# A change to a kernel

A Trainium2 kernel in raw Bass. Each change is traced through the code before it is run; then its result is given, and at the end why.

## The inputs

From the reference program:

~~~python
D_MODEL = 1024
BATCH = 1
SEQ = 128
DEPTH = 4
DEC_BATCH = 1
DEC_SEQ = 256
PAST_LEN = 128
GRID_W = 64
N_MIXERS = 3
N_GMLP_LAYERS = (DEPTH + 2) // 3
N_SSD_LAYERS = (DEPTH + 1) // 3
N_HGRN_LAYERS = DEPTH // 3
ALPHA = (2.0 * DEPTH) ** 0.25
BETA = (8.0 * DEPTH) ** -0.25
LN_EPS = 1e-5
GMLP_CHUNK = 128
GMLP_WIDTH = 2 * D_MODEL
GMLP_GROUPS = 8
GMLP_GROUP_DIM = GMLP_WIDTH // GMLP_GROUPS
SSD_INNER = 2 * D_MODEL
SSD_HEADDIM = 64
SSD_HEADS = SSD_INNER // SSD_HEADDIM
SSD_GROUPS = 4
SSD_STATE = 128
SSD_CONV = 3
SSD_CHUNK = 128
SSD_CONV_DIM = SSD_INNER + 2 * SSD_GROUPS * SSD_STATE
SSD_IN_DIM = SSD_INNER + SSD_CONV_DIM + 2 * SSD_HEADS
HGRN_HEADS = 8
HGRN_KDIM = 128
HGRN_VDIM = D_MODEL // HGRN_HEADS
HGRN_KW = HGRN_HEADS * HGRN_KDIM
HGRN_VW = HGRN_HEADS * HGRN_VDIM
HGRN_CHUNK = 64
HGRN_IN_DIM = 3 * HGRN_KW + 2 * HGRN_VW
N_EXPERTS = 16
N_EXPERT_GROUPS = 4
EXPERTS_PER_GROUP = N_EXPERTS // N_EXPERT_GROUPS
TOP_K = 2
D_EXPERT = 256
~~~

## The kernel

This version passes the check below. Parts that the changes do not touch are left out, as marked.

~~~python
import math
from contextlib import ExitStack
import concourse.bass as bass
import numpy as np
from concourse import mybir
F32 = mybir.dt.float32
F32R = mybir.dt.float32r
U32 = mybir.dt.uint32
I32 = mybir.dt.int32
BF16 = mybir.dt.bfloat16
ALU = mybir.AluOpType
ACT = mybir.ActivationFunctionType
AX = mybir.AxisListType
P = 128
# ... lines 15 to 18 left out
NT = T // P
# ... lines 20 to 24 left out
NE, NG, EG = 16, 4, 4
DE = 256
SH, SP_, SG_, SN = 32, 64, 4, 128
SI = SH * SP_
SSD_IN = 2 * SI + 2 * SG_ * SN + 2 * SH
HH = 8
LEVELS = 7
BIG = 1e30
SUB = 1024
RAW = 4
RING = 8
SPL = 4
MODC = 6 * D // 256
MOD_GROUP = MODC // 6
# ... lines 39 to 55 left out
def moe_order(l):
    mods, order = moe_mods(l), []
    for s in range(STEPS):
        order += [("A", s), ("B", s)] + ([("M", mods[s])] if s in mods else []) + ([("D", s - 1)] if s else [])
# ... lines 60 to 96 left out
    slots, fills, before, held, count, narrow, i = [], [], [], {}, [0] * RING, 0, 0
# ... lines 98 to 117 left out
    def link(self, ins):
        self.n += 1
        ins.then_inc(self.sem, 1)
        self.eng.wait_ge(self.sem, self.n)
def trunk(nc, A, O):
# ... lines 123 to 135 left out
    with ctx:
# ... lines 137 to 169 left out
        def ar(name, shape, dt=F32, kb=0.0):
            return at(name, shape, dt, AR + int(kb * KB))
# ... lines 172 to 222 left out
        xs = ar("xs", [P, 16, T], F32, 0)
        syh = ar("syh", [P, 16, T], F32R, 24)
        syl = ar("syl", [P, 16, T], F32R, 48)
# ... lines 226 to 234 stand in the diff
        dend = ar("dend", [P, NT, 64], F32, 76.25)
        edec = ar("edec", [P, NT, 64], F32, 77)
        ea = ar("ea", [P, 64], F32, 77.75)
        se = [ar("se0", [P, 2, 4, P], F32, 78), ar("se1", [P, 2, 4, P], F32, 67.5)]
        sce = [ar("sce0", [P, 2, 4, P], F32, 82), yr("sce1", [P, 2, 4, P], F32, 8)]
        swt = ar("swt", [P, 4, P], F32, 86)
# ... lines 241 to 250 left out
        dtw = ar("dtw", [P, 6, NT * 64], F32, 82)
# ... lines 252 to 274 left out
        ps = ctx.enter_context(nc.psum_tensor("ps", [P, 8, 512], F32))
        def bank(b):
            return ps[:, b, 0:T]
        raw_in = [sem(f"raw_in{i}") for i in range(RING)]
        hst_out = [sem(f"hst_out{d}") for d in range(2)]
        names = """cols_in x_in consts_set hi_ready lo_ready sub_done w_sub wq_ready mac_step pe_mod_used mod_row mod_summed mod_read cond_ready
            h32_ready hh_ready hl_ready y_ready mean_done diff_ready sq_ready sq_added var_done std_ready norm_ready x_ready
            v_evac v_norm u_evac rows_done rows_read mix_done a_ready s32_ready sh_ready sl_ready gmlp_in
            router_in router_done route_ready const_in below_set iota_ready tok_done thi_ready tlo_ready
            group_ready rank_done slot_ready spread_ready gid_ready cw_ready cws_done cws_ready dslot_ready srow_done srow_ready
# ... lines 285 to 291 stand in the diff
            hms_done hstd rr_ready bc_done g_evac hg_act gated hon_ready hoh_ready hol_ready hmask_set conv_pad st_out edec_ready lb_act lb_vec""".split()
        S = {n: sem(n) for n in names}
        block = ctx.enter_context(nc.Block())
        def c_(name, i, n=1):
            return cols[:, COL[name] + i:COL[name] + i + n]
        @block.sync
        def _(sp):
            def load(c, src):
                p = held_before[c]
                if p is None:
                    if slot_of[c] >= RAW:
                        sp.wait_ge(S["sub_done"], nth[2 * c])
                elif chunk_rows[p] > 0:
                    sp.wait_ge(S["sub_done"], nth[2 * p] + 2)
                elif chunk_rows[p] == -2:
                    sp.wait_ge(S["pe_mod_used"], pe_mod_at.index(p) + 1)
                elif chunk_rows[p] == 0:
                    sp.wait_ge(S["mac_step"], 4 * (mod_at.index(p) + 1))
                else:
                    sp.wait_ge(S["moe_used"], used[p])
                fill(c, src)
            def fill(c, src):
                dst = ring[:, slot_of[c], :].rearrange("p (k n) -> p k n", k=src.shape[1])
                sp.dma_start(dst, src).then_inc(raw_in[slot_of[c]], 16)
# ... lines 316 to 328 left out
            sp.dma_start(cols[:, :], A["cols"]).then_inc(S["cols_in"], 16)
            mview = [A["w_mod"][l].rearrange("(q k p) (g n) -> g q p k n", p=P, k=2, n=D) for l in range(DEPTH)]
            for j in range(START_MODS):
                load_mod(0, j // 2 + MOD_GROUP * (j % 2))
                if j == 3:
                    sp.dma_start(x[:, :, :], A["x_t"]).then_inc(S["x_in"], 16)
                    sp.dma_start(h32[:, :, 0:LS], A["pos_t"]).then_inc(S["x_in"], 16)
                    sp.dma_start(ident[:, :], A["masks"][:, 0:P]).then_inc(S["x_in"], 16)
                    sp.dma_start(le0[:, :], A["masks"][:, P:2 * P]).then_inc(S["const_in"], 16)
                    sp.dma_start(wrt[:, :, :], A["w_router"].rearrange("(k p) e -> p k e", p=P)).then_inc(S["router_in"], 16)
            for l in range(DEPTH):
                kind = ("gmlp", "ssd", "hgrn")[l % 3]
                if kind == "gmlp":
                    g = l // 3
                    win = v8(A["gmlp_w_in"][g])
                    if l:
                        for c in range(EARLY):
                            load(places[l, "v"][c], win[8 + c])
                        sp.wait_ge(S["hl_ready"], 8 * (l + 1))
                    sp.dma_start(gws[:, :, :], A["gmlp_ws"][g]).then_inc(S["gmlp_in"], 16)
                    sp.dma_start(gbs[:, :, :], A["gmlp_bs"][g:g + 1, :].partition_broadcast(P)).then_inc(S["gmlp_in"], 16)
# ... lines 350 to 354 left out
                    run_out(l, v16(A["gmlp_w_out"][g]))
                elif kind == "ssd":
                    w = A["ssd_w_in"][0]
                    run((l, "dt"), 0, 1, v8(w[:, SSD_IN - 256:SSD_IN]))
                    wx = v8(w[:, SI:2 * SI + 2 * SG_ * SN])
# ... lines 360 to 366 stand in the diff
                    for g in range(SG_):
                        if g:
                            sp.wait_ge(S["y_read"], 6 * g)
                        else:
                            sp.wait_ge(S["acs_done"], 2)
                        sp.dma_start(s0[:, :, :], A["s_ssd"][:, :, g * 512:(g + 1) * 512].rearrange("d n c -> n d c")).then_inc(S["s0_in"], 16)
                        if g in (1, 2):
                            run((l, "z"), 2 * g + 2, 2 * g + 4, z)
                    run_out(l, v16(A["ssd_w_out"][0]))
                else:
                    w = v8(A["hgrn_w_in"][0])
                    run((l, "q"), 0, EARLY, w)
                    sp.wait_ge(S["hl_ready"], 8 * (l + 1))
                    sp.dma_start(lvl[:, :, :], A["levels"]).then_inc(S["hgrn_in"], 16)
                    sp.dma_start(hs0[:, :, :, :], A["s_hgrn"]).then_inc(S["hgrn_in"], 16)
# ... lines 382 to 388 left out
                    run_out(l, v8(A["hgrn_w_out"][0]))
                gu_ = A["moe_w_gu"][l].rearrange("e (c k p) n -> e c p k n", p=P, c=2)
                dn = A["moe_w_down"][l].rearrange("e (k p) n -> e p k n", p=P)
                first = {}
                for what, j in moe_order(l):
# ... lines 394 to 397 left out
                    if w >= NG and not first:
                        sp.wait_ge(S["gid_ready"], l + 1)
                        for i in range(NW - NG):
                            first[NG + i] = sp.value_load(gidx[0:1, i:i + 1], min_val=0, max_val=NE - EG)
                    one = slice(w * EG + e, w * EG + e + 1) if w < NG else bass.ds(first[w] + e, 1)
                    load(places[l, what][j], dn[one][0] if what == "D" else gu_[one][0][int(what == "B")])
            sp.wait_ge(S["x_ready"], 8 * (2 * DEPTH + 1))
            sp.dma_start(O["y_t"], x[:, :, :]).then_inc(S["out_done"], 16)
            sp.wait_ge(S["out_done"], 16)
            sp.wait_ge(S["st_out"], 16 * 2 * SG_)
            for d in range(2):
                sp.wait_ge(hst_out[d], 16 * HH)
# ... lines 410 to 422 left out
        def act_ssd(act, l, feed):
            for j in range(24):
                s = sb((l, "xs"), j)
                if j == 0:
                    feed(sb((l, "dt")) + 3)
                    act.wait_ge(S["dt_vec"], 1)
                    act.activation(dtw[:, 2, :], dtw[:, 1, :], ACT.Exp).then_inc(S["dt_act"], 1)
                    act.activation(ea[:, :], c_("alog", 0, 64), ACT.Exp).then_inc(S["dt_act"], 1)
                    act.wait_ge(S["dt_vec"], 2)
                    act.activation(dtw[:, 4, :], dtw[:, 3, :], ACT.Ln).then_inc(S["dt_act"], 1)
                    act.wait_ge(S["dt_vec"], 4)
                    act.activation(dend[:, :, :], dend[:, :, :], ACT.Exp).then_inc(S["dt_act"], 1)
                    act.activation(edec[:, :, :], ps[:, 5, 0:NT * 64].rearrange("p (t h) -> p t h", t=NT),
                                   ACT.Exp).then_inc(S["dt_act"], 1)
                    act.wait_ge(S["conv_pad"], 1)
                feed(s + 3)
                act.wait_ge(S["sub_done"], nth[s] + 1)
                if j >= 2:
                    act.wait_ge(S["conv_ready"], j - 1)
                act.activation(stg[:, j % 2, 1:LC + 1], ps[:, j % 4, 0:LC], ACT.Copy)
                act.activation(stg[:, j % 2, LC + 3:T + 3], ps[:, j % 4, LC:T], ACT.Copy).then_inc(S["stage_ready"], 1)
# ... lines 444 to 449 left out
            for n in range(15):
                act.wait_ge(S["xpose_done"], n + 1)
                t, g = divmod(n, 5)
# ... lines 453 to 460 stand in the diff
                    act.wait_ge(S["stout_read"], 2 * g + d + 1)
                    act.dma_start(O["n_ssd"][d][:, g * 512:(g + 1) * 512],
# ... lines 463 to 470 stand in the diff
                        elif u % 6 == 3:
                            act.wait_ge(S["st_done"], 4 * g + 4)
                        else:
                            act.wait_ge(S["ydone"], u - 1)
                        act.activation(sce[u % 2][:, :, :, :].rearrange("p d r n -> p d (r n)"),
                                       ps[:, 2 * (u % 2):2 * (u % 2) + 2, :], ACT.Exp).then_inc(S["ce_exp"], 1)
# ... lines 477 to 481 left out
            for j in range(17):
                if j % 2 == 0 and j < 8:
                    feed(sb((l, "z"), SCAN_Z + j // 2) + 3)
                if j % 2 == 0 and 2 <= j < 10:
# ... lines 486 to 489 left out
                    act.activation(szt[:, f % 2, :], bank(f % 4), ACT.Silu).then_inc(S["z_act"], 1)
                if j:
# ... lines 492 to 496 left out
                    act.activation(syh[:, j - 1, :], sgy[:, (j - 1) % 2, :], ACT.Copy).then_inc(S["syh_ready"], 1)
            feed(sb((l, "out")) + 3)
            act.wait_ge(S["rms_done"], 16)
            act.activation(srr[:, :], bank(6), ACT.Sqrt, bias=eps[:, 0:1], scale=0.5).then_inc(S["rms_std"], 1)
            for m in range(8):
                feed(sb((l, "out"), 2 * m + 2) + 3)
        def pool_ssd(pool, l, feed):
            pool.memset(stg[:, :, :], 0.0).then_inc(S["conv_pad"], 1)
            feed(sb((l, "z")) + 3)
            for u in range(24):
                if (u % 6) // 2:
                    t, g = (u % 6) // 2, u // 6
                    n = sum(1 for v in range(u) if (v % 6) // 2)
                    pool.wait_ge(S["ce_exp"], n + 1)
                    e = sce[u % 2][:, :, :, :].rearrange("p d r n -> p (d r) n")
                    pool.tensor_tensor(e, e,
                                       bc[:, 4 + g, toks(t)].unsqueeze(1).to_broadcast([P, 8, P]), ALU.mult).then_inc(S["ce_ready"], 1)
                if z_of(u) is not None:
                    feed(sb((l, "z"), z_of(u)) + 3)
            for j in range(16):
                feed(sb((l, "z"), min(SCAN_Z + j // 2, 15)) + 3)
                pool.wait_ge(S["syh_ready"], j + 1)
                pool.tensor_tensor(syl[:, j, :], sgy[:, j % 2, :], syh[:, j, :].bitcast(F32), ALU.subtract).then_inc(S["syl_ready"], 1)
        def pe_ssd(pe, l, claim, release, full, by_token, out_tiles, product, row_blocks, full_block):
            s = sb((l, "dt"))
            pe.wait_ge(S["lo_ready"], nth[s] + 2)
            claim(4, "dt_vec", 1)
# ... lines 524 to 532 left out
            for j in range(2):
                pe.wait_ge(S["lo_ready"], nth[sb((l, "xs"), j)] + 1)
                claim(j, "stage_ready", j + 1)
                first.append((j, full_block(sb((l, "xs"), j), bank(j)), 1))
            row_blocks(l, *first)
            for j in range(24):
                s = sb((l, "xs"), j)
                pe.wait_ge(S["lo_ready"], nth[s] + 1)
                if j >= 2:
                    claim(j % 4, "stage_ready", j + 1)
# ... lines 543 to 549 stand in the diff
                        for d in range(2):
                            c = t * 64 + d * 32
                            ins = pe.matmul(ps[:, 4, c:c + 32], tri[:, d, :], dta[:, t, d * 32:(d + 1) * 32], start=True, stop=True)
                    ins.then_inc(S["acs_done"], 1)
                    pe.matmul(ps[:, 5, 0:NT * 64], ones[:, :], dta[:, :, :].rearrange("p t h -> p (t h)"), start=True,
                              stop=True).then_inc(S["acs_done"], 1)
            pe.wait_ge(S["dt_act"], 5)
# ... lines 557 to 563 left out
                ins.then_inc(S["xpose_done"], 1)
            pe.wait_ge(S["xbc_ready"], 24)
            def seg(u):
                t, h0 = (u % 6) // 2, (u // 6) * 8 + (u % 2) * 4
# ... lines 568 to 574 stand in the diff
                    for r in range(4):
                        ins = pe.matmul(ps[:, 2 * (u % 2) + d, r * P:(r + 1) * P],
                                        dta[:, t, d * 32 + h0 + r:d * 32 + h0 + r + 1].to_broadcast([P, P]), tri[:, d, :],
                                        start=True, stop=True)
                ins.then_inc(S["seg_done"], 1)
            def z_half(f, part):
# ... lines 581 to 584 left out
                for k in range(4 * part, 4 * part + 4):
                    w = slice(k * P, (k + 1) * P)
                    ins = product(bank(4 + f % 2), whi[:, nth[s] % SPL, w], wlo[:, nth[s] % SPL, w], hh[:, k, :], hl[:, k, :],
# ... lines 588 to 590 left out
            for g in range(SG_):
                claim(6 + g % 2, "cb_read", g + 1)
                if g:
                    pe.wait_ge(S["w_ready"], 6 * g)
                for t in range(NT):
                    ins = pe.matmul(ps[:, 6 + g % 2, toks(t)], bc[:, g, toks(t)], bc[:, 4 + g, toks(t)], start=True, stop=True)
                ins.then_inc(S["cb_done"], 1)
                for j, (t, d) in enumerate(STATES):
                    pe.wait_ge(S["xdd_ready"], 4 * g + j + 1)
                    if j < 2:
                        claim(4 + j, "stout_read", 2 * g + j + 1)
                    else:
                        claim(2 + j, "s1_ready", 2 * g + j - 1)
                    pe.matmul(ps[:, 4 + j % 2, :], bt[:, t, g * SN:(g + 1) * SN], xdd[:, j % 2, :], start=True,
                              stop=True).then_inc(S["st_done"], 1)
# ... lines 606 to 608 left out
                for u in range(6 * g, 6 * g + 6):
# ... lines 610 to 614 left out
                    pe.wait_ge(S["cb_read"], g + 1)
                    pe.wait_ge(S["w_ready"], u + 1)
                    if t:
                        n = sum(1 for v in range(u) if (v % 6) // 2)
                        pe.wait_ge(S["ce_ready"], n + 1)
                        pe.wait_ge(S["s1_ready"], 2 * g + 2)
                    claim(6 + u % 2, "y_read", u + 1)
                    for r in range(4):
                        o = ps[64 * (r % 2):64 * (r % 2) + 64, 6 + u % 2, (r // 2) * P:(r // 2 + 1) * P]
                        hc = slice((4 * q + r) * SP_, (4 * q + r + 1) * SP_)
                        ins = pe.matmul(o, xt[:, t, g * 512 + hc.start:g * 512 + hc.stop], swt[:, r, :], start=True, stop=(t == 0))
# ... lines 626 to 628 left out
                    ins.then_inc(S["ydone"], 1)
                    if z_of(u) is not None:
                        z_half(z_of(u), 1)
            for b in range(4):
                release[b] = (S["w_ready"], 24)
            def squares(j):
                pe.wait_ge(S["gsq_ready"], j + 1)
                pe.matmul(bank(6), mean_d[:, :], ssq[:, j % 2, :], start=(j == 0),
                          stop=(j == 15)).then_inc(S["rms_done"], 1)
            claim(6, "rms_std", 1)
            for j in range(16):
                if j % 2 == 0 and j < 8:
# ... lines 641 to 644 left out
                    full(s, bank(f % 4), hh, hl)
# ... lines 646 to 650 left out
        def dve_ssd(dve, l, link, start_residual, residual, out_chunk_mods, mod_take):
            w3 = lambda n: dtw[:, n, :].rearrange("p (t h) -> p t h", t=NT)
            dve.wait_ge(S["sub_done"], nth[sb((l, "dt"))] + 2)
            link(dve.tensor_tensor(w3(0), ps[:, 4, 0:NT * 64].rearrange("p (t h) -> p t h", t=NT),
                                   c_("dtb", 0, 64).unsqueeze(1).to_broadcast([P, NT, 64]), ALU.add))
            link(dve.tensor_scalar(dtw[:, 1, :], dtw[:, 0, :], -1.0, None, ALU.mult))
            dve.tensor_tensor(dtw[:, 1, :], dtw[:, 1, :], dtw[:, 0, :], ALU.min).then_inc(S["dt_vec"], 1)
            dve.wait_ge(S["dt_act"], 1)
            dve.tensor_scalar(dtw[:, 3, :], dtw[:, 2, :], 1.0, None, ALU.add).then_inc(S["dt_vec"], 1)
            dve.wait_ge(S["dt_vec"], 2)
            link(dve.tensor_scalar(dtw[:, 5, :], dtw[:, 3, :], -1.0, None, ALU.add))
            link(dve.tensor_tensor(dtw[:, 5, :], dtw[:, 2, :], dtw[:, 5, :], ALU.subtract))
            link(dve.reciprocal(dtw[:, 1, :], dtw[:, 3, :]))
            link(dve.tensor_tensor(dtw[:, 5, :], dtw[:, 5, :], dtw[:, 1, :], ALU.mult))
            dve.wait_ge(S["dt_act"], 3)
            link(dve.tensor_tensor(dtw[:, 5, :], dtw[:, 5, :], dtw[:, 4, :], ALU.add))
            link(dve.scalar_tensor_tensor(out=dt[:, :, :], in0=w3(0), scalar=0.0, in1=w3(5), op0=ALU.max, op1=ALU.add))
            dve.scalar_tensor_tensor(out=dta[:, :, :], in0=dt[:, :, :], scalar=-1.0,
                                     in1=ea[:, :].unsqueeze(1).to_broadcast([P, NT, 64]), op0=ALU.mult,
                                     op1=ALU.mult).then_inc(S["dt_vec"], 1)
            dve.wait_ge(S["acs_done"], 2)
            link(dve.tensor_copy(acs[:, :, :].rearrange("p t h -> p (t h)"), ps[:, 4, 0:NT * 64]))
            dve.tensor_tensor(dend[:, :, :].rearrange("p t h -> p (t h)"), ps[:, 5, 0:NT * 64],
                              acs[:, :, :].rearrange("p t h -> p (t h)"), ALU.subtract).then_inc(S["dt_vec"], 1)
            dve.wait_ge(S["dt_act"], 4)
            link(dve.tensor_tensor(dend[:, :, :], dend[:, :, :], dt[:, :, :], ALU.mult))
            for j in range(24):
                dve.wait_ge(S["stage_ready"], j + 1)
                if j >= 2:
                    dve.wait_ge(S["xbc_ready"], j - 1)
                a, n = ctm[:, j % 2, 0:T + 2], T + 2
                link(dve.tensor_scalar(a, stg[:, j % 2, 0:n], c_("convw", j), c_("convb", j), ALU.mult, ALU.add))
                link(dve.scalar_tensor_tensor(out=a, in0=stg[:, j % 2, 1:n + 1], scalar=c_("convw", 24 + j), in1=a, op0=ALU.mult, op1=ALU.add))
                dve.scalar_tensor_tensor(out=a, in0=stg[:, j % 2, 2:n + 2], scalar=c_("convw", 48 + j), in1=a, op0=ALU.mult,
# ... lines 685 to 701 stand in the diff
                for i in range(2):
                    f = 4 * g + 2 * q + i
                    ins = dve.scalar_tensor_tensor(out=xs[:, f, toks(t)], in0=xs[:, f, toks(t)], scalar=c_("dskip", f),
                                                   in1=ps[:, 6 + u % 2, i * P:(i + 1) * P], op0=ALU.mult, op1=ALU.add)
                ins.then_inc(S["y_read"], 1)
            dve.wait_ge(S["xpose_read"], 15)
            for g in range(SG_):
                if g:
                    y_out(6 * g - 1)
                for j, (t, d) in enumerate(STATES):
                    if 4 * g + j >= 2:
                        dve.wait_ge(S["st_done"], 4 * g + j - 1)
                    dve.tensor_tensor(by_head(xdd[:, j % 2, :]), by_head(xt[:, t, g * 512:(g + 1) * 512]), heads(dend, t, d, g),
                                      ALU.mult).then_inc(S["xdd_ready"], 1)
                dve.wait_ge(S["s0_in"], 16 * (g + 1))
                for j in (2, 3):
                    t, d = STATES[j]
# ... lines 719 to 744 stand in the diff
                        f = z_pair(u)
                        dve.wait_ge(S["z_act"], f + 2)
                        dve.wait_ge(S["y_read"], 6 * g)
                        dve.tensor_tensor(xs[:, f:f + 2, :], xs[:, f:f + 2, :], ps[:, 4:6, 0:T], ALU.mult).then_inc(S["gz_ready"], 2)
            y_out(23)
            dve.wait_ge(S["y_read"], 24)
# ... lines 751 to 763 left out
            for m in range(KD):
                out_chunk_mods(l, m, 1)
                dve.wait_ge(S["sub_done"], nth[sb((l, "out"), 2 * m + 1)] + 1)
                link(dve.tensor_tensor(sout[:, m % 2, :], bank(m % 4), srr[:, :], ALU.mult))
# ... lines 768 to 770 left out
        def act_hgrn(act, l, feed):
            feed(sb((l, "q")) + 3)
            act.wait_ge(S["lb_vec"], 1)
            act.activation(lbt2[:, 0:64], lbt2[:, 0:64], ACT.Exp).then_inc(S["lb_act"], 1)
            for j in range(8):
# ... lines 776 to 778 left out
                act.activation(hq[:, j, :], bank(j % 4), ACT.Copy).then_inc(S["q_evac"], 1)
            for j in range(16):
# ... lines 781 to 783 left out
                act.activation(hk[:, j // 8, j % 8, :], bank(j % 4), ACT.Sigmoid).then_inc(S["f_act"], 1)
            for c in range(4):
# ... lines 786 to 788 left out
                for t in range(NT):
                    ins = act.activation(hv[:, t, c * 256:(c + 1) * 256], ps[:, 3 * (c % 2) + t, 0:256], ACT.Copy)
                ins.then_inc(S["vi_evac"], 1)
                if c < 2:
                    act.wait_ge(S["k_ready"], 8 * (c + 1))
                    act.activation(hf[:, c, :, :], hf[:, c, :, :], ACT.Ln).then_inc(S["f_ln"], 1)
            feed(sb((l, "g")) + 3)
            def head_over(h):
                act.wait_ge(S["o_done"], h + 1)
                act.activation(hq[:, h, :], bank(2), ACT.Copy)
                act.activation(hk[:, 1, h, :], bank(2), ACT.Square).then_inc(S["o_read"], 1)
            def key_decay(h, i):
# ... lines 801 to 805 left out
                act.activation(hkh[:, n % 2, :], hf[:, d, h, toks(t)], ACT.Exp, scale=-1.0,
                               bias=hf[:, d, h, last:last + 1]).then_inc(S["kh_exp"], 1)
            def state_decay(h):
                for j in (2, 3):
# ... lines 810 to 813 left out
                    act.activation(hed[:, d:d + 1], hf[:, d, h, last:last + 1], ACT.Exp).then_inc(S["edec_ready"], 1)
            def state_out(h, j):
# ... lines 816 to 818 left out
                act.activation(hsto[j][:, :], ps[:, 6 + j, 0:P], ACT.Copy).then_inc(S["stout_read"], 1)
                act.wait_ge(S["stout_read"], 2 * SG_ + 2 * h + j + 1)
# ... lines 821 to 825 left out
            for h in range(HH):
                more = h + 1 < HH
                for j in range(LEVELS):
# ... lines 829 to 832 left out
                    act.activation(uw[:, :, :], uw[:, :, :], ACT.Exp).then_inc(S["u_exp"], 1)
                    if j == 0:
                        if h:
                            act.wait_ge(S["sub_done"], nth[sb((l, "g"), h - 1)] + 1)
                            act.activation(hf[:, 0, h - 1, :], bank(GATE_BANK), ACT.Copy).then_inc(S["g_evac"], 1)
# ... lines 838 to 840 left out
                    if j == 2:
                        if h:
                            head_over(h - 1)
                        act.activation(hqe[:, :, :], hf[:, :, h, LC:T], ACT.Exp).then_inc(S["qe_exp"], 1)
# ... lines 845 to 852 left out
            act.activation(hrt[:, :, :], ps[:, 2, SUM_COL:SUM_COL + NT * HH].rearrange("p (t h) -> p t h", h=HH), ACT.Sqrt, bias=eps[:, 0:1],
                           scale=1.0 / P).then_inc(S["hstd"], 1)
            act.wait_ge(S["sub_done"], nth[sb((l, "g"), HH - 1)] + 1)
            act.activation(hf[:, 0, HH - 1, :], bank(GATE_BANK), ACT.Silu).then_inc(S["hg_act"], 1)
            for d in range(2):
                act.wait_ge(hst_out[d], 16 * HH)
            for j in range(HH):
                act.wait_ge(S["hon_ready"], j + 1)
                act.activation(hoh[:, j, :], hon[:, j % 2, :], ACT.Copy).then_inc(S["hoh_ready"], 1)
# ... lines 862 to 878 left out
        def border(h, j, rev=False):
# ... lines 880 to 882 left out
            return a.unsqueeze(3).to_broadcast([P, T // (2 << j), 2, 1 << j])
# ... lines 884 to 887 left out
        def pool_hgrn(pool, l, feed):
# ... lines 889 to 894 left out
            def decay(n):
# ... lines 896 to 900 left out
                pool.tensor_tensor(out, crossed(h, j), border(h, j, True), ALU.subtract).then_inc(S["w_sub"], 1)
            decay(0)
            for n in range(LEVELS * HH):
# ... lines 904 to 909 left out
                if j == 4:
                    pool.wait_ge(S["qe_exp"], h + 1)
                    pool.tensor_tensor(hqe[:, :, :], hqe[:, :, :], hq[:, h, LC:T].unsqueeze(1).to_broadcast([P, 2, LS]),
# ... lines 913 to 915 left out
            for j in range(8):
                pool.wait_ge(S["hoh_ready"], j + 1)
                pool.tensor_tensor(hol[:, j, :], hon[:, j % 2, :], hoh[:, j, :].bitcast(F32), ALU.subtract).then_inc(S["hol_ready"], 1)
        def pe_hgrn(pe, l, claim, release, full, by_token, out_tiles, mod_sum, product, row_blocks, full_block):
            first = []
            for part, n, name in (("q", 8, "q_evac"), ("f", 16, "f_act")):
                for j in range(n):
# ... lines 923 to 925 left out
                    if part == "q" and j < 4:
                        first.append((max(0, j - 1), full_block(s, bank(j)), 1))
# ... lines 928 to 969 left out
            def state(h, i):
                n, (t, d) = 4 * h + i, STATES[i]
                pe.wait_ge(S["khT_read"], n + 1)
                if i >= 2:
                    pe.wait_ge(S["stout_read"], 2 * SG_ + 2 * h + i - 1)
# ... lines 975 to 1033 left out
        def dve_hgrn(dve, l, link, start_residual, residual, out_chunk_mods, mod_take, mod_chunk):
# ... lines 1035 to 1085 left out
            def produce(g):
                h, j = divmod(g, HL)
                if j:
# ... lines 1089 to 1091 left out
                    dve.tensor_tensor(out, border(h, j - 1), paired(hf_flat, h, j - 1), ALU.subtract).then_inc(S["u_sub"], 1)
# ... lines 1093 to 1178 left out
        def _(act):
            fed = [0]
            def high(n):
                s0 = order_of[n]
                split_waits(act, n)
                act.activation(split_sub(whi, s0), raw_sub(s0), ACT.Copy).then_inc(S["hi_ready"], 1)
# ... lines 1185 to 1189 left out
            def layer_norm(q, last=False):
# ... lines 1191 to 1194 left out
                act.activation(std[:, :], bank(5), ACT.Sqrt, bias=eps[:, 0:1]).then_inc(S["std_ready"], 1)
# ... lines 1196 to 1198 left out
                for k in range(KD):
                    act.wait_ge(S["norm_ready"], 8 * q + k + 1)
                    act.activation(x[:, k, :], y[:, k, :], ACT.Identity, scale=c_("lng", (2 * l + w) * 8 + k),
                                   bias=c_("lnb", (2 * l + w) * 8 + k)).then_inc(S["x_ready"], 1)
                    if w and not last:
                        act.wait_ge(S["h32_ready"], 8 * (q + 1) + k + 1)
                        act.activation(hh[:, k, :], h32[:, k, :], ACT.Copy).then_inc(S["hh_ready"], 1)
            def gmlp(l):
# ... lines 1207 to 1214 left out
                for t in range(NT):
                    act.wait_ge(S["gstat_done"], 3 * u + t + 1)
                    act.activation(grs[:, t, 0:1], gmv[:, t, 1:2], ACT.Sqrt, bias=eps[:, 0:1]).then_inc(S["gstd_done"], 1)
                def product_high(j):
                    act.wait_ge(S["s32_ready"], 16 * u + j + 1)
                    act.activation(gsh[:, j, :], gs32[:, j % 2, :], ACT.Copy).then_inc(S["sh_ready"], 1)
                for j in range(16):
# ... lines 1222 to 1226 left out
                    act.activation(gu[:, j % 4, :], bank(j % 4), ACT.Gelu).then_inc(S["u_evac"], 1)
# ... lines 1228 to 1234 left out
            def experts(l):
                n0 = STEPS * l
                def tokens_high(i):
                    act.wait_ge(S["tok_done"], 6 * l + i + 1)
                    act.activation(thi[:, i % NT, (i // NT) * 512:(i // NT) * 512 + 512], ps[:, i % 4, :], ACT.Copy).then_inc(S["thi_ready"], 1)
                def hidden_over(s):
# ... lines 1241 to 1243 left out
                    act.activation(hidt[:, s % 2, :, :].rearrange("p a n -> p (a n)"), ps[:, 2, (s % 2) * DE:(s % 2 + 1) * DE],
                                   ACT.Copy).then_inc(S["hidt_ready"], 1)
                def window_high(w):
                    act.wait_ge(S["moe_used"], used[places[l, "D"][EG * w + EG - 1]])
                    for h in range(2):
                        act.activation(ohi[:, w, 512 * h:512 * h + 512], ps[:, OUT_BANKS[w % 2][h], :], ACT.Copy).then_inc(S["ohi_ready"], 1)
# ... lines 1250 to 1253 left out
                for k in range(KD):
                    act.wait_ge(S["gather_done"], 16 * l + 2 * k + 1)
                    act.activation(xg[:, 0:NG, k, :], ps[:, 2 * (k % 2), :].rearrange("p (w n) -> p w n", n=P), ACT.Copy).then_inc(S["xg_ready"], 1)
                    act.wait_ge(S["gather_done"], 16 * l + 2 * k + 2)
                    act.activation(xg[:, NG:NW, k, :], ps[:, 2 * (k % 2) + 1, 0:(NW - NG) * P].rearrange("p (w n) -> p w n", n=P),
                                   ACT.Copy).then_inc(S["xg_ready"], 1)
# ... lines 1260 to 1277 left out
            for k in range(KD):
                act.wait_ge(S["h32_ready"], k + 1)
                act.activation(hh[:, k, :], h32[:, k, :], ACT.Copy).then_inc(S["hh_ready"], 1)
# ... lines 1281 to 1288 left out
                feed(sb((l, "A")) + 3)
# ... lines 1290 to 1294 left out
        def _(pool):
            fed = [0]
            def low(n):
                s0 = order_of[n]
                pool.wait_ge(S["hi_ready"], n + 1)
                pool.tensor_tensor(split_sub(wlo, s0), raw_sub(s0), split_sub(whi, s0).bitcast(F32),
                                   ALU.subtract).then_inc(S["lo_ready"], 1)
# ... lines 1302 to 1306 left out
            def hidden_low(n):
                for k in range(KD):
                    pool.wait_ge(S["hh_ready"], 8 * n + k + 1)
                    pool.tensor_tensor(hl[:, k, :], h32[:, k, :], hh[:, k, :].bitcast(F32),
                                       ALU.subtract).then_inc(S["hl_ready"], 1)
            def gmlp(l):
                u = l // 3
                for j in range(16):
                    feed(min(sb((l, "u"), j) + 6, sb((l, "u"), 15) + 3))
                    pool.wait_ge(S["sh_ready"], 16 * u + j + 1)
                    pool.tensor_tensor(gsl[:, j, :], gs32[:, j % 2, :], gsh[:, j, :].bitcast(F32),
                                       ALU.subtract).then_inc(S["sl_ready"], 1)
# ... lines 1319 to 1334 left out
            pool.tensor_tensor(below[:, :], le0[:, :], ident[:, :], ALU.subtract).then_inc(S["below_set"], 1)
# ... lines 1336 to 1342 left out
                feed(sb((l, "A")) + 3)
# ... lines 1344 to 1348 left out
        def _(pe):
# ... lines 1350 to 1497 left out
            def experts(l):
# ... lines 1499 to 1549 left out
                pe.matmul(bank(6), ones[:, :], dslot[:, :, :].rearrange("p t n -> p (t n)"), start=True, stop=True).then_inc(S["srow_done"], 1)
# ... lines 1551 to 1629 left out
        def _(dve):
# ... lines 1631 to 1651 left out
            def mod_take(group):
                l, g = divmod(group, 6)
                dve.wait_ge(S["mod_summed"], group + 1)
                dve.tensor_tensor(mods[:, l % 2, 8 * g:8 * g + 8, :], ps[:, 7, 0:16].rearrange("p (j c) -> p j c", c=2),
                                  c_("bmod", 48 * l + 8 * g, 8).unsqueeze(2).to_broadcast([P, 8, 2]), ALU.add).then_inc(S["mod_read"], 1)
# ... lines 1657 to 1674 left out
            def layer_norm(q, last=False):
# ... lines 1676 to 1679 left out
                for j in range(4):
                    dve.tensor_tensor(y[:, 2 * j:2 * j + 2, :], y[:, 2 * j:2 * j + 2, :],
                                      bank(6).unsqueeze(1).to_broadcast([P, 2, T]), ALU.subtract).then_inc(S["diff_ready"], 1)
# ... lines 1683 to 1705 left out
            def gmlp(l):
# ... lines 1707 to 1712 left out
                for t in range(NT):
# ... lines 1714 to 1717 left out
                    dve.bn_aggr(gmv[:, t, :], gst[:, t, :, :]).then_inc(S["gstat_done"], 1)
                for t in range(NT):
                    dve.wait_ge(S["gstd_done"], 3 * u + t + 1)
# ... lines 1721 to 1751 left out
            def route(l):
# ... lines 1753 to 1796 left out
                dve.tensor_tensor(dslot[:, :, :], ident[:, :].unsqueeze(1).to_broadcast([P, NT, P]),
                                  slot[:, :].unsqueeze(2).to_broadcast([P, NT, P]), ALU.mult).then_inc(S["dslot_ready"], 1)
# ... lines 1799 to 1817 left out
                dve.tensor_tensor(cw8[:, :, EG:2 * EG], sv(6), cw8[:, :, 0:EG].bitcast(F32), ALU.subtract).then_inc(S["cw_ready"], 1)
            def tokens_low(l, i):
                dve.wait_ge(S["thi_ready"], 2 * NT * l + i + 1)
                a = slice((i // NT) * 512, (i // NT) * 512 + 512)
                dve.tensor_tensor(tlo[:, i % NT, a], ps[:, i % 4, :], thi[:, i % NT, a].bitcast(F32), ALU.subtract).then_inc(S["tlo_ready"], 1)
            def experts(l):
# ... lines 1824 to 1830 left out
                dve.tensor_copy(srow[:, :], bank(6)).then_inc(S["srow_ready"], 1)
                dve.wait_ge(S["cws_ready"], l + 1)
                def window_low(w):
                    for h in range(2):
                        dve.wait_ge(S["ohi_ready"], 2 * (NW * l + w) + h + 1)
                        dve.tensor_tensor(olo[:, w, 512 * h:512 * h + 512], ps[:, OUT_BANKS[w % 2][h], :],
                                          ohi[:, w, 512 * h:512 * h + 512].bitcast(F32), ALU.subtract).then_inc(S["olo_ready"], 1)
# ... lines 1838 to 1890 left out
def masks():
# ... lines 1892 to 1894 left out
    lim = lambda m: np.where(m > 0, 0.0, -BIG).astype(np.float32)
# ... lines 1896 to 1908 left out
    ar, ac = r[:, None] * freq[None, :], col[:, None] * freq[None, :]
    pos = np.concatenate([np.sin(ar), np.cos(ar), np.sin(ac), np.cos(ac)], -1).astype(np.float32)
    return np.ascontiguousarray(pos.T.reshape(KD, P, LS).transpose(1, 0, 2))
def kernel(**inputs):
# ... lines 1913 to 1941 left out
    A = {k: nc.dram_tensor(k, a.shape, mybir.dt.from_np(a.dtype), kind="ExternalInput").ap() for k, a in arrays.items()}
# ... lines 1943 to 1951 left out
~~~

## The check

Each version is built for the chip and then run in the instruction-level simulator with its race detector on. The run must end, and the outputs must be finite and agree with the reference within bounds. A version can fail by a data race, a semaphore race, a deadlock, NaN or inf, wrong values, a read of memory that it has not written, or a refusal by the build. The simulator fills memory that was never written with NaN and refuses most reads of bytes that still belong to an earlier tile. The race detector takes semaphore waits and drains, with what follows from them, as order. Queue order serves between TensorE's matmuls and transposes, except in the row-tile case below; on another engine it does not order a compute instruction's write after an earlier compute instruction's read, whatever the distance. It also counts as data races, when nothing orders them, two engines on one PSUM bank and 32-partition quadrant, reads included; two matmuls from different row tiles of one tiling mode into one bank and quadrant; and two Pool instructions in which different Q7 cores both read or both write the same 16 partitions, the cores being counted from each operand's start partition. A wait on an engine's compute instruction covers its earlier compute instructions. Most reads of SBUF or PSUM bytes last written under another tensor's name are refused, padding included.

## Change 1, to the kernel above

~~~diff
--- before.py
+++ after.py
@@ -226,9 +226,8 @@
         bc = ar("bc", [P, 8, T], F32, 24)
         xt = ar("xt", [P, NT, SI], F32, 36)
         bt = ar("bt", [P, NT, 4 * SN], F32, 60)
-        cb = ar("cb", [P, NT, P], F32, 66)
-        tri = ar("tri", [P, 2, P], F32, 72)
-        lim = ar("lim", [P, 2, P], F32, 73)
+        cb = [ar("cb0", [P, NT, P], F32, 66), ar("cb1", [P, NT, P], F32, 72.5)]
+        tri = ar("tri", [P, 2, P], F32, 71.5)
         dt = ar("dt", [P, NT, 64], F32, 74)
         dta = ar("dta", [P, NT, 64], F32, 74.75)
         acs = ar("acs", [P, NT, 64], F32, 75.5)
@@ -285,7 +284,7 @@
             gather_done xg_ready moe_used sg_ready hid_ready hidt_done hidt_ready ohi_ready olo_ready back_ready moe_done
             dve_step out_done ssd_in gstat_done gstd_done dt_act dt_vec acs_done
             stage_ready conv_ready xbc_ready xpose_done xpose_read cb_done cb_read s0_in
-            xdd_ready st_done s1_ready stout_read seg_done seg_ready exp_ready ce_exp ce_ready w_ready ydone y_read
+            xdd_ready st_done s1_ready stout_read seg_done seg_read exp_ready ce_exp ce_ready w_ready ydone y_read
             z_act gz_ready gy_ready gsq_ready syh_ready syl_ready rms_done rms_std
             hgrn_in q_evac f_act k_ready f_ln scan_ready vi_evac u_sub u_exp uw_ready lv_done lv_read
             kh_exp kh_ready khT_done khT_read hst_done hs1_ready qe_exp qe_ready o_done o_read
@@ -360,7 +359,6 @@
                     run((l, "xs"), 0, EARLY - 1, wx)
                     sp.wait_ge(S["hl_ready"], 8 * (l + 1))
                     sp.dma_start(tri[:, :, :], A["masks"][:, P:3 * P]).then_inc(S["ssd_in"], 16)
-                    sp.dma_start(lim[:, :, :], A["masks"][:, 3 * P:5 * P]).then_inc(S["ssd_in"], 16)
                     run((l, "xs"), EARLY - 1, 12, wx)
                     z = v8(w[:, 0:SI])
                     run((l, "z"), 0, 4, z)
@@ -453,8 +451,6 @@
                 dst = xt[:, t, g * 512:(g + 1) * 512] if g < 4 else bt[:, t, :]
                 act.activation(dst, ps[:, 4 + n % 4, :], ACT.Copy).then_inc(S["xpose_read"], 1)
             for g in range(SG_):
-                act.wait_ge(S["cb_done"], g + 1)
-                act.activation(cb[:, :, :].rearrange("p t n -> p (t n)"), bank(6 + g % 2), ACT.Copy).then_inc(S["cb_read"], 1)
                 for d in range(2):
                     act.wait_ge(S["st_done"], 4 * g + d + 1)
                     act.activation(sce[0][:, d, :, :].rearrange("p a b -> p (a b)"), ps[:, 4 + d, :], ACT.Copy).then_inc(S["stout_read"], 1)
@@ -463,8 +459,19 @@
                                   sce[0][:, d, :, :].rearrange("p a b -> p (a b)")).then_inc(S["st_out"], 16)
                 for u in range(6 * g, 6 * g + 6):
                     t = (u % 6) // 2
-                    act.wait_ge(S["seg_ready"], u + 1)
-                    act.activation(se[u % 2][:, :, :, :], se[u % 2][:, :, :, :], ACT.Exp).then_inc(S["exp_ready"], 1)
+                    act.wait_ge(S["seg_done"], u + 1)
+                    if u == 0:
+                        act.wait_ge(S["dt_vec"], 4)
+                    if u >= 2:
+                        act.wait_ge(S["w_ready"], u - 1)
+                    for d in range(2):
+                        for r in range(4):
+                            h = d * 32 + g * 8 + (u % 2) * 4 + r
+                            ins = act.activation(se[u % 2][:, d, r, :], ps[:, 2 * (u % 2) + d, r * P:(r + 1) * P], ACT.Relu,
+                                                 bias=acs[:, t, h:h + 1], scale=-1.0)
+                    ins.then_inc(S["seg_read"], 1)
+                    act.wait_ge(S["seg_read"], u + 1)
+                    act.activation(se[u % 2][:, :, :, :], se[u % 2][:, :, :, :], ACT.Exp, scale=-1.0).then_inc(S["exp_ready"], 1)
                     if t:
                         if u % 6 == 2:
                             act.wait_ge(S["st_out"], 32 * (g + 1))
@@ -543,7 +550,7 @@
                     full(s, bank(j % 4), hh, hl)
                 if j == 1:
                     pe.wait_ge(S["dt_vec"], 3)
-                    pe.wait_ge(S["ssd_in"], 32)
+                    pe.wait_ge(S["ssd_in"], 16)
                     claim(5, "dt_act", 5)
                     claim(4, "dt_vec", 4)
                     for t in range(NT):
@@ -568,7 +575,7 @@
                 if u < 2:
                     claim(2 * u, "w_ready", 0); claim(2 * u + 1, "w_ready", 0)
                 else:
-                    pe.wait_ge(S["seg_ready"], u - 1)
+                    pe.wait_ge(S["seg_read"], u - 1)
                     if ((u - 2) % 6) // 2:
                         pe.wait_ge(S["ce_exp"], sum(1 for v in range(u - 1) if (v % 6) // 2))
                 for d in range(2):
@@ -685,17 +692,6 @@
                                          op1=ALU.add).then_inc(S["conv_ready"], 1)
             heads = lambda a, t, d, g: a[:, t, d * 32 + 8 * g:d * 32 + 8 * g + 8].unsqueeze(2).to_broadcast([P, 8, SP_])
             by_head = lambda a: a.rearrange("p (h w) -> p h w", w=SP_)
-            def segment(u):
-                t, h0 = (u % 6) // 2, (u // 6) * 8 + (u % 2) * 4
-                dve.wait_ge(S["seg_done"], u + 1)
-                if u >= 2:
-                    dve.wait_ge(S["w_ready"], u - 1)
-                for d in range(2):
-                    for r in range(4):
-                        ins = dve.scalar_tensor_tensor(out=se[u % 2][:, d, r, :], in0=ps[:, 2 * (u % 2) + d, r * P:(r + 1) * P],
-                                                       scalar=acs[:, t, d * 32 + h0 + r:d * 32 + h0 + r + 1], in1=lim[:, d, :],
-                                                       op0=ALU.subtract, op1=ALU.min)
-                ins.then_inc(S["seg_ready"], 1)
             def y_out(u):
                 t, g, q = (u % 6) // 2, u // 6, u % 2
                 dve.wait_ge(S["ydone"], u + 1)
@@ -719,26 +715,25 @@
                     link(dve.tensor_tensor(by_head(s1[:, d, :]), by_head(s0[:, d, :]), heads(edec, t, d, g), ALU.mult))
                     dve.wait_ge(S["st_done"], 4 * g + j + 1)
                     dve.tensor_tensor(s1[:, d, :], s1[:, d, :], ps[:, 4 + j % 2, :], ALU.add).then_inc(S["s1_ready"], 1)
-                if g == 0:
-                    segment(0)
+                dve.wait_ge(S["cb_done"], g + 1)
+                for d in range(2):
+                    ins = dve.tensor_tensor(cb[d][:, :, :], bank(6 + g % 2).rearrange("p (t n) -> p t n", t=NT),
+                                            tri[:, d, :].unsqueeze(1).to_broadcast([P, NT, P]), ALU.mult)
+                ins.then_inc(S["cb_read"], 1)
                 for u in range(6 * g, 6 * g + 6):
-                    t, h0 = (u % 6) // 2, g * 8 + (u % 2) * 4
-                    if u + 1 < 24:
-                        segment(u + 1)
+                    t = (u % 6) // 2
                     dve.wait_ge(S["exp_ready"], u + 1)
+                    dve.wait_ge(S["cb_read"], g + 1)
                     e = se[u % 2]
-                    for r in range(4):
-                        ins = dve.tensor_scalar(e[:, 1, r, :], e[:, 1, r, :], dt[:, t, 32 + h0 + r:33 + h0 + r], None, ALU.mult)
+                    for d in range(2):
+                        for r in range(4):
+                            h = d * 32 + g * 8 + (u % 2) * 4 + r
+                            ins = dve.scalar_tensor_tensor(out=e[:, d, r, :], in0=e[:, d, r, :], scalar=dt[:, t, h:h + 1], in1=cb[d][:, t, :],
+                                                           op0=ALU.mult, op1=ALU.mult)
                     link(ins)
-                    for r in range(4):
-                        ins = dve.scalar_tensor_tensor(out=e[:, 0, r, :], in0=e[:, 0, r, :], scalar=dt[:, t, h0 + r:h0 + r + 1],
-                                                       in1=e[:, 1, r, :], op0=ALU.mult, op1=ALU.add)
-                    link(ins)
-                    dve.wait_ge(S["cb_read"], g + 1)
                     if u:
                         dve.wait_ge(S["ydone"], u)
-                    dve.tensor_tensor(swt[:, :, :], e[:, 0, :, :], cb[:, t, :].unsqueeze(1).to_broadcast([P, 4, P]),
-                                      ALU.mult).then_inc(S["w_ready"], 1)
+                    dve.tensor_tensor(swt[:, :, :], e[:, 0, :, :], e[:, 1, :, :], ALU.add).then_inc(S["w_ready"], 1)
                     if u % 6:
                         y_out(u - 1)
                     if z_pair(u) is not None:
~~~

### Trace

1. The hunks in order.
- Arena: `cb` (one buffer at 66) becomes `cb0` at 66 and `cb1` at 72.5; `tri` moves from 72 to 71.5; `lim` at 73 goes.
- Names: `seg_ready` becomes `seg_read`.
- Sync: the `lim` load goes, so `ssd_in` gets 16 instead of 32.
- ScalarE: the `cb` copy goes; eight Relu activations per u from PSUM banks 2(u%2)+d into `se`, then Exp with scale -1.
- TensorE: `ssd_in` wait 32 becomes 16; the `seg` bank wait uses `seg_read`.
- VectorE: `segment` goes; a masked `cb[d]` is made; the weights use `cb[d]`; a plain add writes `swt`.

2. Space. T is not printed, but `edec` at 77 to `ea` at 77.75 with NT*64*4 bytes gives NT=3, T=384. `cb0` is 3*128*4 = 1536 B = 1.5 KiB: 66 to 67.5, where `se1` starts at 67.5. `se1` is 2*4*128*4 = 4 KiB: 67.5 to 71.5. `tri` is 1 KiB: 71.5 to 72.5. `cb1` is 72.5 to 74, and `dt` starts at 74. The pieces abut without overlap.

3. Who else uses 71.5 to 74? `tri` formerly started at 72, so bytes 71.5 to 72 are new for it. The neighbour `stg` and `ctm` declarations are among left-out lines 241 to 250, and `dtw` is at 82. The old map left 71.5 to 72 unoccupied between `se1` and `tri`, except by the end of `syl` (48 to 72). Could an earlier layer's buffer cover it? The `tri` load stays behind `sp.wait_ge(S["hl_ready"], 8 * (l + 1))`, which held for the old load at 72 and for `lim` up to 74. Whether a buffer of the early phase lies at 71.5 alone is not printed. `cb1` is first written late, after `cb_done`, over the old `lim` and half of `tri`; nothing of that earlier use remains. A written-under-another-name read does not occur: `tri` is loaded whole before `pe.wait_ge(S["ssd_in"], 16)`, and `cb1` is written whole by VectorE before it is read.

4. `ssd_in` counts. One load gives 16, and TensorE waits for 16. The old code waited for 32 with two loads, so no other load in the left-out lines raised this semaphore before that point. VectorE reads `tri` too: is that ordered after the load? `dve.wait_ge(S["cb_done"], g + 1)` waits on TensorE, whose earlier stream waited for `ssd_in` 16. That transitive order covers the DMA.

5. Mathematics of the new decay. The old value was exp(min(ps - acs, lim)), with lim 0 where the mask permits and -BIG elsewhere. The new `se` is relu(-ps + acs), then exp(-that) = exp(min(ps - acs, 0)). ScalarE computes func(scale*in + bias), as its Trainium skill page states, so scale -1 and bias `acs` agree. Masked places now carry a finite factor of at most 1, and the zero comes from `tri`. Does `tri` hold the same triangle as `lim`? `lim = lambda m: np.where(m > 0, 0.0, -BIG)` builds the limit from a mask m, and masks columns P:3P and 3P:5P are the two-mask and two-limit pairs.

6. Orientation of that mask. In `seg`, lhsT is dta broadcast over the free axis and rhs is `tri[:, d, :]`, so ps[m, n] = sum over k of dta[k]*tri[k, n], the cumulative sum at n. `acs` uses `tri` as lhsT: acs[m] = sum over k of tri[k, m]*dta[k]. With d=0, tri[k, n]=1 for k<=n (`le0` is the P:2P slice). The difference ps[n]-acs[m] is permitted at m<=n, which is tri[m, n]. For d=1 the mirror k>=n gives m>=n, again tri[m, n]. The `cb` matmul has lhsT `bc[:, g]` and rhs `bc[:, 4+g]`, so partition is the source m and column the target n. The product has the right orientation. At the diagonal both masks include it: the old lim would be 0 where m>0, consistent. The sum e0*dt0*cb*tri0 + e1*dt1*cb*tri1 equals the old (e0*dt0 + e1*dt1)*cb.

7. Masked values: 0 times something finite? exp(-relu) lies in 0 to 1, and dt and cb are finite, so no NaN. The whole of se and both PSUM banks (4*128 = 512 columns) is written before being read.

8. ScalarE neighbours. For u=0: wait `seg_done` 1, `dt_vec` 4. `dt_vec` 3 is `dta`, and 4 follows the linked `acs` copy on VectorE, so `acs` is visible. `dt_vec` 4 was awaited earlier by ScalarE too. Relu and Exp: the eight Relus write `se[u%2]`, the last raises `seg_read`, and `act.wait_ge(S["seg_read"], u + 1)` sits before Exp, which covers the earlier seven. `seg_read` is raised 24 times, only here. For u>=2, `w_ready` u-1 guards `se[u%2]` against VectorE of u-2: w_ready u-1 is its add, the last reader. That holds for u=2 (1) and u=23 (22).

9. Is the first write of `se[0]` and `se[1]` at u=0 and 1 ordered after previous users of 78 to 82 and 67.5 to 71.5? Formerly VectorE wrote these after `xpose_read` 15 and its states. Now ScalarE writes, after its own 15 `xpose_read` copies and after `seg_done`. `ctm` and `stg` are undisplayed; they could lie here. VectorE's last convolution raises `xbc_ready` or is followed by it; the transposes were gated on `pe.wait_ge(S["xbc_ready"], 24)` before `seg`. So `seg_done` 1 covers all the VectorE convolution writes. The Pool memset of `stg` precedes `conv_pad`, also awaited. Closed by the xbc_ready wait.

10. PSUM banks 0 to 3. Can `seg(u)` overwrite before ScalarE's Relu of u-2? TensorE waits `seg_read` u-1, raised by the final Relu of u-2, and where u-2 has t>0 also `ce_exp`, for the ce Exp that reads the same banks. The lines in 606 to 614 are omitted and the diff changes no line there. If they waited on `seg_ready`, the removed name would raise a KeyError; the diff shows both name uses altered, and lines 606 to 614 are not printed. ScalarE performs the Relu, `exp_ready` and then ce exp in order, so an `exp_ready` wait there would also cover the Relu. Such a wait still implies `seg_read`.
The release at the end, `release[b] = (S["w_ready"], 24)`, follows the exp of 23 through `exp_ready`.

11. Banks 6 and 7. `cb_done` g+1, then VectorE reads bank 6+g%2. `cb_read` is raised on the second read, once per g, so 4 in all. TensorE waits `cb_read` g+1 before y matmuls to banks 6 and 7. `claim(6 + g % 2, "cb_read", g + 1)` registers the release. Formerly ScalarE read cb while y_out of VectorE might run; now both are VectorE. Bank 6+g%2 being written by TensorE at cb: claims on the `y_read` of the last y are satisfied when VectorE runs `y_out(6*g-1)` at the start of g.

12. Overwriting `cb[d]` at g+1: earlier readers are VectorE weights of u=6g+5. Queue order does not order a write after an earlier read on VectorE. VectorE's `y_out(6g-1)` waits `ydone` 6g, and TensorE's that y waited `w_ready` 6g, the add after the linked reads; moreover the link itself waits on the last product. Closed.

13. The weights. `cb_read` wait by VectorE itself orders `cb[d]` writes before use. `link(ins)` covers the eight products before the add. The add reads e[0], e[1], writes `swt` after `ydone` u. The in-place `e` against ScalarE's Exp is ordered by `exp_ready`. All SBUF operands start at partition 0; the cb multiplication has one PSUM input and one SBUF input, legal.

14. Deadlock. Old order: segment(u+1) before weights u. Now ScalarE for u=0 in group g follows `stout_read` copies, which need `st_done` 4g+2. VectorE's `cb_done` g+1 precedes st matmuls on TensorE. TensorE's `seg(u)` for u+1 waits `seg_read` u-1. For a group boundary: seg(6g+6) may be issued in the body of group g; its ScalarE reader comes after `st_done` 4(g+1)+2. Does TensorE wait for `seg_read` 6g+7 before those states? seg(6g+8) waits `seg_read` 6g+7 and is issued after the states unless lookahead exceeds one or two. Prologue claims for u<2 and the removed VectorE lookahead of one (segment(6g+6) ran in group g while TensorE had to have issued it) show lookahead of at least one. With a lookahead of two, seg(6g+7) waits `seg_read` 6g+6, the last Relu in group g: fine.
ScalarE at u waits `w_ready` u-1, needing `exp_ready` u-1, already issued. At u%6==3, `st_done` 4g+4 needs `xdd_ready`, which VectorE issues before weights. At other t>0 u but u%6==2, which waits `st_out`, `ydone` u-1 needs `w_ready` u-1 and `ce_ready` of u-2; Pool follows. No cycle is seen.

15. ScalarE's `sce[0]` copies and st_out are unchanged; `se0` at 78 to 82 abuts `sce0` at 82. `st_done` for bank 4+d reads is unaffected.

16. Weighing. Riskiest new access is ScalarE's Relu write into `se[u%2]` and the PSUM banks it reads; `w_ready` u-1, `seg_done` u+1 and TensorE's `seg_read` u-1 close it. The residue is the half KiB under `tri` at 71.5 and the undisplayed lines 606 to 614. The forecast is a pass.

Verdict before the run: it passes the check (chance of passing: 84 in 100).

### Result

The version passed the check. It also gave the right result on a Trainium2 chip.

## Why change 1 passed

A near version produced NaN or inf:

~~~text
NonfiniteError: dt.float32@ps_set+256:[[4096, 128], [1, 128]]_acted has 636 nonfinite elements, 3.8818359375%
~~~

From that version to this one (the hunks that bear on the fault; 6 others are left out):

~~~diff
--- before.py
+++ after.py
@@ -472,7 +468,9 @@
                         for r in range(4):
                             h = d * 32 + g * 8 + (u % 2) * 4 + r
-                            ins = act.activation(se[u % 2][:, d, r, :], ps[:, 2 * (u % 2) + d, r * P:(r + 1) * P], ACT.Exp,
-                                                 bias=acs[:, t, h:h + 1])
-                    ins.then_inc(S["exp_ready"], 1)
+                            ins = act.activation(se[u % 2][:, d, r, :], ps[:, 2 * (u % 2) + d, r * P:(r + 1) * P], ACT.Relu,
+                                                 bias=acs[:, t, h:h + 1], scale=-1.0)
+                    ins.then_inc(S["seg_read"], 1)
+                    act.wait_ge(S["seg_read"], u + 1)
+                    act.activation(se[u % 2][:, :, :, :], se[u % 2][:, :, :, :], ACT.Exp, scale=-1.0).then_inc(S["exp_ready"], 1)
                     if t:
                         if u % 6 == 2:
@@ -683,6 +680,4 @@
             dve.tensor_tensor(dend[:, :, :].rearrange("p t h -> p (t h)"), ps[:, 5, 0:NT * 64],
                               acs[:, :, :].rearrange("p t h -> p (t h)"), ALU.subtract).then_inc(S["dt_vec"], 1)
-            dve.wait_ge(S["dt_ln"], 1)
-            dve.tensor_tensor(acs[:, :, :], w3(1), acs[:, :, :], ALU.subtract).then_inc(S["bias_ready"], 1)
             dve.wait_ge(S["dt_act"], 4)
             link(dve.tensor_tensor(dend[:, :, :], dend[:, :, :], dt[:, :, :], ALU.mult))
@@ -732,6 +727,8 @@
                     e = se[u % 2]
                     for d in range(2):
-                        ins = dve.scalar_tensor_tensor(out=e[:, d, :, :], in0=e[:, d, :, :], scalar=HUGE,
-                                                       in1=cb[d][:, t, :].unsqueeze(1).to_broadcast([P, 4, P]), op0=ALU.min, op1=ALU.mult)
+                        for r in range(4):
+                            h = d * 32 + g * 8 + (u % 2) * 4 + r
+                            ins = dve.scalar_tensor_tensor(out=e[:, d, r, :], in0=e[:, d, r, :], scalar=dt[:, t, h:h + 1], in1=cb[d][:, t, :],
+                                                           op0=ALU.mult, op1=ALU.mult)
                     link(ins)
                     if u:
~~~

The easiest place to break it is the masked half of each decay, where `ps - acs` is positive. The old code cut it off with `lim` before Exp; this change drops `lim` and masks afterwards through `cb[d]`, so at masked places Exp no longer gets -BIG.

The line that keeps it right is the `ACT.Relu` with `bias=acs[:, t, h:h + 1], scale=-1.0`. By the ScalarE skill page's `func(scale * in + bias)` it gives max(acs - ps, 0), and the following Exp with `scale=-1.0` cannot exceed 1. The zeros of `tri` in `cb[d]` then remove a finite number.

The near version applied `ACT.Exp` straight to `ps` with a bias of w3(1) minus `acs`, which leaves masked exponents unbounded. Its message names a [128, 128] read of row length 4096 at offset 256. `ps` has 8*512 = 4096 per row, and 256 is r = 2 in bank 0, so likely d = 0 with u even; 636 of 16384 is 3.88%. `_acted` points to the activation's own result. The later `HUGE` min acts only after that, so it could not satisfy this check. That the checker rejects the intermediate is read from the message. Whether that clamp would have sufficed on a chip is not run.

The trace in hindsight. The forecast was right. Steps 5 and 7 decided it: a masked place carries "a finite factor of at most 1", and exp(-relu) lies in 0 to 1. The near run confirms that this bound matters, though step 16 names the `se` and bank ordering as the riskiest access instead.

Step 12 is false in its index: for the write of `cb[d]` at g+1 after readers at u=6g+5 it cites "`y_out(6g-1)` waits `ydone` 6g". The call is `y_out(6g+5)`, waiting `ydone` 6g+6 behind `w_ready` 6g+6. Its conclusion stands. Step 9 says the transposes were gated on `pe.wait_ge(S["xbc_ready"], 24)`; that wait stands after the loop that raises `xpose_done`, so it gates `seg` and what follows, which is enough for its conclusion. Step 14 says `seg(u)` for u+1 waits `seg_read` u-1; by the code `seg(u)` waits u-1, so seg(u+1) waits u, and the step's later counts use the right index.

Steps 3, 9, 10 and 14 leaned on left-out lines: the bytes at 71.5, who raises `xbc_ready`, and lines 606 to 614 with the lookahead. The pass settles these for the simulator, and the chip gave the right result.

To carry over. To carry over, when a mask moves from before an Exp to after it, check that the exponent is still bounded on the masked places, since this checker rejects a nonfinite activation result even where a later clamp would remove it.
